# A change to a kernel

A Trainium2 kernel in Tile. Each change is traced through the code before it is run; then its result is given, and at the end why.

## The inputs

From the reference program:

~~~python
D_MODEL = 1024
BATCH = 1
SEQ = 128
DEPTH = 2
DEC_BATCH = 1
DEC_SEQ = 256
PAST_LEN = 128
GRID_W = 64
N_BRANCH = 4
BRANCH_W = 256
RET_HEADS = 4
RET_DK = 64
RET_DV = 64
S5_GROUPS = 16
S5_GROUP_CH = 16
S5_STATE = 64
GLA_HEADS = 4
GLA_DK = 32
GLA_DV = 64
GLA_RANK = 16
GLA_TAU = 16.0
NA_HEADS = 4
NA_DH = 64
NA_WIN_H = 8
NA_WIN_W = 16
D_FF = 4 * D_MODEL
CHUNK = 64
QBLOCK = 128
ROPE_BASE = 10000.0
EPS = 1e-6
IN_SIZES = (RET_HEADS * RET_DK, RET_HEADS * RET_DK, RET_HEADS * RET_DV, RET_HEADS * RET_DV,
            S5_GROUPS * S5_GROUP_CH,
            GLA_HEADS * GLA_DK, GLA_HEADS * GLA_DK, GLA_HEADS * GLA_DV, GLA_HEADS * GLA_DV, 2 * GLA_RANK,
            NA_HEADS * NA_DH, NA_HEADS * NA_DH, NA_HEADS * NA_DH)
D_IN = sum(IN_SIZES)
kernel_name = 'hybrid_diffusion_gated_branch_step'
_first_inputs = setup_inputs
_narrow_inputs = setup_inputs
~~~

The reference program's inputs, by name, type and shape:

~~~text
x_prompt: float32 [1, 128, 1024]
x_sample: float32 [1, 256, 1024]
c: float32 [1, 1024]
cache_na_k: float32 [1, 2, 128, 4, 64]
cache_na_v: float32 [1, 2, 128, 4, 64]
state_ret: float32 [1, 2, 2, 4, 64, 64]
state_s5: float32 [1, 2, 2, 16, 64, 2]
state_gla: float32 [1, 2, 2, 4, 32, 64]
c_ctx: float32 [1024]
w_ada: float32 [2, 1024, 6144]
b_ada: float32 [2, 6144]
g_norm: float32 [2, 4, 1024]
w_in: float32 [2, 1024, 2848]
ret_log_decay: float32 [2, 2, 4]
ret_gn: float32 [2, 256]
s5_lambda_re: float32 [2, 2, 16, 64]
s5_lambda_im: float32 [2, 2, 16, 64]
s5_log_dt: float32 [2, 2, 16]
s5_b_re: float32 [2, 2, 16, 64, 16]
s5_b_im: float32 [2, 2, 16, 64, 16]
s5_c_re: float32 [2, 2, 16, 16, 64]
s5_c_im: float32 [2, 2, 16, 16, 64]
s5_d: float32 [2, 256]
s5_w_glu: float32 [2, 256, 512]
s5_b_glu: float32 [2, 512]
gla_w_gate: float32 [2, 2, 16, 128]
gla_b_gate: float32 [2, 2, 128]
gla_gn: float32 [2, 256]
na_rpb: float32 [2, 4, 15, 31]
w_branch: float32 [2, 4, 256, 1024]
w_merge: float32 [2, 1024, 4096]
b_merge: float32 [2, 4096]
w_out: float32 [2, 1024, 1024]
w_mlp1: float32 [2, 1024, 4096]
w_mlp2: float32 [2, 4096, 1024]
~~~

## The kernel

This version passes the check below. Parts that the changes do not touch are left out, as marked.

~~~python
import math
from contextlib import ExitStack
import numpy as np
import concourse.bacc as bacc
import concourse.bass as bass
from concourse import bass_utils, mybir
from concourse.tile import TileContext
F32 = mybir.dt.float32
F32R = mybir.dt.float32r
I32 = mybir.dt.int32
U8 = mybir.dt.uint8
AF = mybir.ActivationFunctionType
ALU = mybir.AluOpType
ADD, SUB, MUL = ALU.add, ALU.subtract, ALU.mult
D = 1024
NCTX = 128
NLAT = 256
T = NCTX + NLAT
DEPTH = 2
KT = D // 128
FF = 4096
EPS = 1e-6
G = 16
NB = T // 8
GRID_W = 64
_OFF = np.cumsum([0, 256, 256, 256, 256, 256, 128, 128, 256, 256, 32, 256, 256, 256])
O_RQ, O_RK, O_RV, O_RG, O_SU, O_GQ, O_GK, O_GV, O_GG, O_GLR, O_NQ, O_NK, O_NV = [int(o) for o in _OFF[:13]]
C_GN, C_BADA, C_BMRG, C_BGLU, C_RGN, C_GGN, C_GB, C_RLC, C_RLB = 0, 32, 80, 112, 116, 118, 120, 122, 126
NCOL = 134
class Kernel:
    def __init__(self, ctx, tc, d):
        self.tc, self.nc, self.d = tc, tc.nc, d
        ent = ctx.enter_context
        self.sb = ent(tc.tile_pool(name="sb", bufs=1))
        self.ps = ent(tc.tile_pool(name="ps", bufs=1, space=bass.MemoryType.PSUM))
        self.n = 0
        self.stream = []
        self.loaded = []
    def tile(self, tag, shape, dt=F32, bufs=1):
        self.n += 1
        return self.sb.tile(list(shape), dt, tag=tag, name=f"{tag}_{self.n}", bufs=bufs)
    def c1(self, shape=(128, T), dt=F32):
        return self.tile("c1", shape, dt, 6)
    def c3(self, shape, dt=F32):
        return self.tile("c3", shape, dt, 6)
    def mid(self, shape, dt=F32):
        return self.tile("mid", shape, dt, 3)
    def sm(self, shape, dt=F32):
        return self.tile("sm", shape, dt, 12)
    def row(self, tag, dt=F32, shape=(128, 8, T)):
        return self.tile(tag, shape, dt, 1)
    def psum(self, tag, shape, bufs):
        self.n += 1
        return self.ps.tile(list(shape), F32, tag=tag, name=f"{tag}_{self.n}", bufs=bufs)
    def mmps(self, n=T, p=128):
        return self.psum("mm", [p, n], 3)
    def xps(self, n=512, p=128):
        return self.psum("mx", [p, n], 5)
    def split(self, hi, lo, src):
        self.nc.scalar.copy(hi, src)
        self.nc.vector.tensor_tensor(lo, src, hi.bitcast(F32), op=SUB)
    def queue(self, aps):
        self.stream += list(aps)
    def prefetch(self, n):
        nc = self.nc
        while self.stream and len(self.loaded) < n:
            ap = self.stream.pop(0)
            cols = ap.shape[-1]
            wf = self.tile("wf", [128, 1024], bufs=3)
            nc.sync.dma_start(wf[:, :cols], ap)
            wh = self.tile("wh", [128, 1024], F32R, 3)
            wl = self.tile("wl", [128, 1024], F32R, 3)
            self.split(wh[:, :cols], wl[:, :cols], wf[:, :cols])
            self.loaded.append((wh, wl))
    def next_w(self):
        self.prefetch(3)
        return self.loaded.pop(0)
    def mm3(self, out, lh, ll, rh, rl, start, stop):
        mm = self.nc.tensor.matmul
        mm(out, lh, rh, start=start, stop=False)
        mm(out, lh, rl, start=False, stop=False)
        mm(out, ll, rh, start=False, stop=stop)
    def gemm_a(self, out, xs, start=True, stop=True, m=128):
        wh, wl = self.next_w()
        for k, (xh, xl) in enumerate(xs):
            self.mm3(out, wh[:, k * m:(k + 1) * m], wl[:, k * m:(k + 1) * m], xh, xl,
                     start and k == 0, stop and k == len(xs) - 1)
    def load(self, tag, name, shape, dt=F32, eng=None):
        t = self.tile(tag, shape, dt)
        (eng or self.nc.gpsimd).dma_start(t, self.d[name])
        return t
    def constants(self):
# ... lines 93 to 100 left out
        self.gmask = self.tile("gmask", [128, 7, 128], U8)
        nc.scalar.copy(self.gmask, gm)
        self.rope = self.load("rope", "c_rope", [128, 2, NLAT])
        self.ones = self.tile("ones", [128, 128])
        nc.vector.memset(self.ones, 1.0)
        self.sel = self.load("sel", "c_sel", [2, 2, 128], eng=nc.scalar)
        self.negh = self.tile("negh", [128, 12])
        nc.vector.memset(self.negh, -0.5)
        self.glrp = self.tile("glrp", [128, T])
        nc.gpsimd.memset(self.glrp, 0.0)
        self.wgate = self.tile("wgate", [128, 2, 128])
        nc.gpsimd.memset(self.wgate, 0.0)
    def exp_acc(self, out, x, n):
        v = self.nc.vector
        kf, r, p, ki = self.sm([128, n]), self.sm([128, n]), self.sm([128, n]), self.sm([128, n], I32)
        v.tensor_scalar(kf, x, 1.0 / math.log(2.0), 12582912.0, op0=MUL, op1=ADD)
        v.tensor_scalar(kf, kf, 12582912.0, -126.0, op0=SUB, op1=ALU.max)
        v.tensor_scalar(kf, kf, 127.0, None, op0=ALU.min)
        v.scalar_tensor_tensor(r, kf, -0.693359375, x, op0=MUL, op1=ADD)
# ... lines 120 to 127 left out
    def cmul(self, eng, ore, oim, are, aim, bre, bim, shape, neg_im=False):
        m = [self.c1(shape) for _ in range(4)]
        eng.tensor_tensor(m[0], are, bre, op=MUL)
        eng.tensor_tensor(m[1], aim, bim, op=MUL)
        eng.tensor_tensor(m[2], are, bim, op=MUL)
        eng.tensor_tensor(m[3], aim, bre, op=MUL)
        eng.tensor_tensor(ore, m[0], m[1], op=SUB)
        eng.tensor_tensor(oim, m[2], m[3], op=ADD)
        if neg_im:
            eng.tensor_scalar(oim, oim, -1.0, None, op0=MUL)
    def s5_setup(self):
# ... lines 139 to 145 left out
        dt, xr, xi, e = (self.tile(f"s5t{i}", sh) for i in range(4))
# ... lines 147 to 151 left out
        v.tensor_scalar(q, xi, 1.0 / (2 * math.pi), 12582912.0, op0=MUL, op1=ADD)
        v.tensor_scalar(q, q, 12582912.0, None, op0=SUB)
        c1, c2 = 6.28125, 1.93500518798828125e-3
        v.scalar_tensor_tensor(r, q, -c1, xi, op0=MUL, op1=ADD)
# ... lines 156 to 169 left out
        for _ in range(2):
# ... lines 171 to 190 left out
        coef = self.tile("s5coef", [128, 2, n])
# ... lines 192 to 196 left out
        v.tensor_tensor(d2, nr, lim, op=MUL)
        v.tensor_tensor(a1, a1, d2, op=SUB)
        v.tensor_tensor(coef[:, 1], a1, den, op=MUL)
        mu = self.tile("s5mu", [128, 2, 2, n])
# ... lines 201 to 204 left out
        pw = self.tile("s5pw", [128, 2, n, 9])
        pv = self.tile("s5pv", [128, 2, n, 8])
# ... lines 207 to 215 left out
    def s5_tables(self, l, ev, ew):
# ... lines 217 to 233 left out
        for a in range(4):
            vt = self.mid([128, 2, 2, 2, 128])
            for dr in range(2):
                dp = slice(dr * 8 + 2 * a, dr * 8 + 2 * a + 2)
                ldp = slice(l * 16 + dr * 8 + 2 * a, l * 16 + dr * 8 + 2 * a + 2)
                sh = [128, 2, 8, 16]
                vv = self.c3([128, 2, 2, 8, 16])
                self.cmul(ev, vv[:, 0], vv[:, 1],
                          bb[:, 0, dp].unsqueeze(2).to_broadcast(sh), bb[:, 1, dp].unsqueeze(2).to_broadcast(sh),
                          self.s5_pv[:, 0, ldp].unsqueeze(3).to_broadcast(sh),
                          self.s5_pv[:, 1, ldp].unsqueeze(3).to_broadcast(sh), sh)
                ps = self.xps()
                for ri in range(2):
                    for j in range(2):
                        s = 2 * ri + j
                        nc.tensor.transpose(ps[:, s * 128:(s + 1) * 128],
                                            vv[:, ri, j].rearrange("p k h -> p (k h)"), self.ident)
                nc.scalar.copy(vt[:, :, dr], ps.rearrange("p (r j n) -> p r j n", r=2, j=2))
            nc.sync.dma_start(d["s5_vt"][l, a], vt)
        for a in range(4):
            half = a // 2
            w = self.mid([128, 2, 2, 2, 9, 16])
            for dr in range(2):
                dp = slice(dr * 8 + 2 * a, dr * 8 + 2 * a + 2)
                ldp = slice(l * 16 + dr * 8 + 2 * a, l * 16 + dr * 8 + 2 * a + 2)
                sh = [128, 2, 9, 16]
                self.cmul(ew, w[:, 0, dr], w[:, 1, dr],
                          bc[:, 1, 0, dp].unsqueeze(2).to_broadcast(sh), bc[:, 1, 1, dp].unsqueeze(2).to_broadcast(sh),
                          self.s5_pw[:, 0, ldp].unsqueeze(3).to_broadcast(sh),
                          self.s5_pw[:, 1, ldp].unsqueeze(3).to_broadcast(sh), sh, neg_im=True)
            nc.sync.dma_start(d["s5_w"][l, a], w)
            if a % 2 == 0:
                ps = self.xps()
            for j in range(2):
# ... lines 268 to 272 left out
                def wt(ri, dr, lo, hi):
                    return w[:, ri, dr, j, lo:hi].rearrange("p a h -> p (a h)")
                def mm(c, lh, rh, start, stop):
                    nc.tensor.matmul(o[:, c], lh, rh, start=start, stop=stop, tile_position=(0, 32 * pp))
                f, b, z = slice(112, 240), slice(0, 112), slice(112, 128)
                mm(f, lf[0], wt(0, 0, 0, 8), True, False)
                mm(f, lf[1], wt(1, 0, 0, 8), False, False)
                mm(b, lb[0], wt(0, 1, 1, 8), False, False)
                mm(b, lb[1], wt(1, 1, 1, 8), False, False)
                mm(z, lb[0], wt(0, 1, 8, 9), False, False)
                mm(z, lb[1], wt(1, 1, 8, 9), False, True)
            if a % 2 == 1:
                nc.scalar.copy(strip[:, half], ps[:, 0:240])
                nc.vector.tensor_tensor(strip[:, half, 112:128], strip[:, half, 112:128], dg[:, half], op=ADD)
        nc.sync.dma_start(d["s5_strip"][l].rearrange("(a p) n -> p a n", p=128), strip)
    def silu_c(self, outs):
        nc = self.nc
        c, th, s = self.mid([2, D]), self.mid([2, D]), self.mid([2, D])
        nc.scalar.dma_start(c, self.d["c2"])
        nc.scalar.activation(th, c, AF.Tanh, scale=0.5)
        nc.vector.scalar_tensor_tensor(s, th, 1.0, c, op0=ADD, op1=MUL)
        self.cb = outs
        for g in range(2):
            for h in range(2):
                ps = self.xps()
                nc.tensor.matmul(ps, self.sel[:, g], s[:, h * 512:(h + 1) * 512], start=True, stop=True)
                nc.scalar.mul(outs[g][:, h * 512:(h + 1) * 512], ps, 0.5)
    def layer_cols(self, l):
        cols = self.tile("cols", [128, NCOL], bufs=2)
        self.nc.scalar.dma_start(cols, self.d["cols"][l])
        mod = self.tile("mod", [128, 48, 2], bufs=2)
        return cols, mod
    def ada(self, l, cm, first, count):
        nc = self.nc
        cols, mod = cm
        for n in range(first, first + count):
            w = self.tile("wf", [128, D], bufs=3)
            nc.sync.dma_start(w, self.d["w_ada"][l, n])
            for g in range(2):
                o = mod[:, n, g:g + 1]
                j = self.mid([128, D])
                if (2 * n + g) % 3 < 2:
                    nc.vector.scalar_tensor_tensor(j, w, 1.0, self.cb[g], op0=MUL, op1=MUL, accum_out=o)
                else:
                    nc.gpsimd.tensor_tensor(j, w, self.cb[g], op=MUL)
                    nc.scalar.activation(j, j, AF.Copy, accum_out=o)
        fs = slice(first, first + count)
        b = cols[:, C_BADA + first:C_BADA + first + count].unsqueeze(2).to_broadcast([128, count, 2])
        nc.vector.tensor_tensor(mod[:, fs], mod[:, fs], b, op=ADD)
    def mod_scale(self, tag, part, gn, plus1, half):
        v = self.nc.vector
        o = self.tile(tag, [128, 8, 2], bufs=2)
        gb = self.cols[:, C_GN + 8 * gn:C_GN + 8 * gn + 8].unsqueeze(2).to_broadcast([128, 8, 2])
        v.scalar_tensor_tensor(o, self.mod[:, 8 * part:8 * part + 8], 1.0 if plus1 else 0.0, gb, op0=ADD, op1=MUL)
        if half:
            v.tensor_scalar(o, o, 0.5, None, op0=MUL)
        return o
    def sumsq(self, acc, src, scale=1.0):
        sq = self.tile("nacc", [128, T], bufs=2) if acc is None else self.c1()
        self.nc.scalar.activation(sq, src, AF.Square, scale=scale)
        if acc is None:
            return sq
        self.nc.vector.tensor_tensor(acc, acc, sq, op=ADD)
        return acc
    def rstd_rows(self, acc):
        nc = self.nc
        ps = self.xps()
# ... lines 340 to 351 left out
    def apply_norm(self, acc, scale, shift):
# ... lines 353 to 356 left out
        for k in range(KT):
# ... lines 358 to 361 left out
            self.split(hh[:, k], hl[:, k], h)
            hs.append((hh[:, k], hl[:, k]))
        return hs
    def residual(self, m, acc):
        nc = self.nc
        rb = self.rstd_rows(acc)
        acc = None
        for k in range(KT):
            u = self.c1()
            e = (nc.vector, nc.gpsimd) if k % 2 == 0 else (nc.gpsimd, nc.vector)
            e[0].tensor_tensor(u, m[:, k], rb, op=MUL)
            e[1].tensor_tensor(self.x[:, k], self.x[:, k], u, op=ADD)
            acc = self.sumsq(acc, self.x[:, k])
        return acc
    def gate_silu(self, o, hs):
        nc = self.nc
        for i in range(2):
            ps = self.mmps()
            self.gemm_a(ps, hs)
            th = self.c1()
            nc.scalar.activation(th, ps, AF.Tanh, scale=0.5)
            nc.vector.scalar_tensor_tensor(o[:, i], th, 1.0, ps, op0=ADD, op1=MUL)
    def gemm_v(self, o, hs):
        nc = self.nc
        ps = [self.mmps(256) for _ in range(3)]
# ... lines 387 to 397 left out
    def put_branch(self, br, i, y):
        if self.brh is None:
            self.brh, self.brl = self.row("rE", F32R), self.row("rX", F32R)
        self.split(self.brh[:, 2 * br + i], self.brl[:, 2 * br + i], y)
# ... lines 402 to 425 left out
            nc.vector.scalar_tensor_tensor(xc[:, i], xc[:, i], gn[:, i:i + 1], gate[:, i], op0=MUL, op1=MUL)
        for i in range(2):
            self.put_branch(br, i, xc[:, i])
    def s5_in(self, l, hs):
        nc, d = self.nc, self.d
        for half in range(2):
            ps = self.mmps()
            self.gemm_a(ps, hs)
            su = self.c1([128, 8, NB])
            nc.scalar.copy(su.rearrange("p k c -> p c k"), ps.rearrange("p (c k) -> p c k", k=8))
            nc.scalar.dma_start(d["s5_u"][l, half * 128:(half + 1) * 128], su.rearrange("p k c -> p (k c)"))
        self.u8 = self.c3([128, G, NB])
        src = d["s5_u"][l].rearrange("(g h) (k c) -> k h g c", h=16, k=8)
        for k in range(8):
            nc.gpsimd.dma_start(self.u8[16 * k:16 * k + 16], src[k])
    def s5_scan(self, l):
        nc, d, g = self.nc, self.d, self.nc.gpsimd
        vx = self.row("rC", shape=(128, 2, 2, 16, NB))
        vs, xs = vx[:, 0], vx[:, 1]
        for a in range(4):
            vt = self.mid([128, 2, 2, 2, 128])
            nc.sync.dma_start(vt, d["s5_vt"][l, a])
            ps = self.xps()
            pv = ps[:, 0:8 * NB].rearrange("p (j d r c) -> p j d r c", j=2, d=2, r=2)
            for j in range(2):
                for dr in range(2):
                    for ri in range(2):
                        for par in range(2):
                            r = slice(64 * par, 64 * par + 64)
                            nc.tensor.matmul(pv[r, j, dr, ri], vt[:, ri, dr, j, r], self.u8[:, 4 * a + 2 * j + par],
                                             start=True, stop=True)
            for ri in range(2):
                f0, b0 = slice(2 * a, 2 * a + 2), slice(8 + 2 * a, 10 + 2 * a)
                nc.scalar.copy(vs[:, ri, f0], pv[:, :, 0, ri])
                nc.scalar.copy(vs[:, ri, b0, 0:16], pv[:, :, 1, ri, 15::-1])
                nc.scalar.copy(vs[:, ri, b0, 16:48], pv[:, :, 1, ri, 47:15:-1])
        xbd = self.row("rB", shape=(128, 2, 2, 16, NB))
        g.memset(xbd, 0.0)
        fin = self.sm([128, 2, 16])
        ls = slice(l * 16, l * 16 + 16)
        mu = self.s5_mu
        for ri in range(2):
            g.memset(xs[:, ri, :, 0:1], 0.0)
            g.tensor_copy(xs[:, ri, :, 16], self.s5_x0[:, ri, ls])
        for s in range(31):
            ns = 2 if s < 16 else 1
            c0 = slice(s, s + 17, 16) if ns == 2 else slice(16 + s, 17 + s)
            c1 = slice(s + 1, s + 18, 16) if ns == 2 else slice(17 + s, 18 + s)
            sh = [128, 2, 16, ns]
            p, q = self.sm(sh), self.sm(sh)
            xi = xs[:, :, :, c0]
            g.tensor_tensor(p, xi, mu[:, 0, :, ls].unsqueeze(3).to_broadcast(sh), op=MUL)
            for ri in range(2):
                g.tensor_tensor(q[:, ri], xi[:, 1 - ri], mu[:, 1, ri, ls].unsqueeze(2).to_broadcast([128, 16, ns]), op=MUL)
            g.tensor_tensor(p, p, vs[:, :, :, c0], op=ADD)
            if s == 15:
                g.tensor_tensor(fin, p[:, :, :, 0], q[:, :, :, 0], op=ADD)
                g.tensor_tensor(xs[:, :, :, 32], p[:, :, :, 1], q[:, :, :, 1], op=ADD)
            else:
                g.tensor_tensor(xs[:, :, :, c1], p, q, op=ADD)
        nc.gpsimd.dma_start(d["o_s5"][l], fin)
        for par in range(2):
            r = slice(64 * par, 64 * par + 64)
            for ri in range(2):
                nc.scalar.copy(xbd[r, par, ri, 0:8], xs[r, ri, 0:8])
                nc.scalar.copy(xbd[r, par, ri, 8:16, 0:16], xs[r, ri, 8:16, 15::-1])
                nc.scalar.copy(xbd[r, par, ri, 8:16, 16:48], xs[r, ri, 8:16, 47:15:-1])
        self.xbd = xbd
    def s5_out(self, l):
        nc, d = self.nc, self.d
        v = nc.vector
        y = self.c3([128, G, NB])
        ksrc = d["s5_strip"][l].rearrange("(g h) n -> h g n", h=16)
        for pp in range(2):
            mk = self.mid([128, 8, 128])
            for k in range(8):
                nc.sync.dma_start(mk[16 * k:16 * k + 16], ksrc[:, 8 * pp:8 * pp + 8, (7 - k) * 16:(7 - k) * 16 + 128])
            ps = self.xps()
            for aa in range(2):
                w = self.mid([128, 2, 2, 2, 9, 16])
                nc.sync.dma_start(w, d["s5_w"][l, 2 * pp + aa])
                for j in range(2):
                    pair = 4 * pp + 2 * aa + j
                    c = 2 * (2 * aa + j) * NB
                    for par in range(2):
                        nc.tensor.matmul(ps[:, c + par * NB:c + (par + 1) * NB], mk[:, 4 * aa + 2 * j + par],
                                         self.u8[:, 2 * pair + par], start=par == 0, stop=False)
                    for dr in range(2):
                        tt = slice(1, 9) if dr == 0 else slice(0, 8)
                        for ri in range(2):
                            nc.tensor.matmul(ps[:, c:c + 2 * NB], w[:, ri, dr, j, tt].rearrange("p a h -> p (a h)"),
                                             self.xbd[:, :, ri, dr * 8 + pair, :], start=False, stop=dr == 1 and ri == 1)
            nc.scalar.copy(y[:, 8 * pp:8 * pp + 8], ps[:, 0:8 * NB].rearrange("p (g c) -> p g c", c=NB))
        dst = d["s5_y"][l].rearrange("(g h) (k c) -> k h g c", h=16, k=8)
        for k in range(8):
            nc.gpsimd.dma_start(dst[k], y[16 * k:16 * k + 16])
        yt = self.c3([128, 2, T])
        nc.gpsimd.dma_start(yt, d["s5_y"][l].rearrange("(a p) n -> p a n", p=128))
        u = self.c3([128, 2, T])
        v.tensor_tensor(u, yt, yt, op=MUL)
        v.tensor_scalar(u, u, 0.044715, 1.0, op0=MUL, op1=ADD)
        v.tensor_tensor(u, u, yt, op=MUL)
        nc.scalar.activation(u, u, AF.Tanh, scale=math.sqrt(2.0 / math.pi))
        v.scalar_tensor_tensor(u, u, 1.0, yt, op0=ADD, op1=MUL)
        ge = self.c3([128, 2, T])
        for a in range(2):
            nc.scalar.mul(ge[:, a].rearrange("p (c k) -> p k c", k=8), u[:, a].rearrange("p (k c) -> p k c", k=8), 0.5)
        wg = self.mid([128, 2, 512])
        nc.sync.dma_start(wg, d["w_glu"][l])
        for i in range(2):
            pa, pg = self.xps(), self.xps()
            for k in range(2):
                nc.tensor.matmul(pa[:, 0:T], wg[:, k, i * 128:(i + 1) * 128], ge[:, k], start=k == 0, stop=k == 1)
                nc.tensor.matmul(pg[:, 0:T], wg[:, k, 256 + i * 128:256 + (i + 1) * 128], ge[:, k], start=k == 0, stop=k == 1)
            th, a, yb = self.c1(), self.c1(), self.c1()
            nc.scalar.activation(th, pg[:, 0:T], AF.Tanh, scale=0.5, bias=self.bglu_h[:, 2 + i:3 + i])
            nc.scalar.activation(a, pa[:, 0:T], AF.Identity, scale=0.5, bias=self.bglu_h[:, i:i + 1])
            v.scalar_tensor_tensor(yb, th, 1.0, a, op0=ADD, op1=MUL)
            self.put_branch(1, i, yb)
    def gla_in(self, l, hs):
# ... lines 546 to 556 left out
        ps = self.mmps()
        self.gemm_a(ps, hs)
        nc.scalar.mul(self.gq, ps, 32 ** -0.5)
        ps = self.mmps()
        self.gemm_a(ps, hs)
        nc.scalar.copy(self.gk, ps)
        ps = self.mmps(T, 32)
        self.gemm_a(ps, hs, m=32)
# ... lines 565 to 580 left out
        for dr in range(2):
            nc.vector.tensor_tensor(la[:, dr, :, 1:129], la[:, dr, :, 1:129],
                                    az[:, dr].rearrange("p (a b) -> p a b", b=128), op=SUB)
        nc.vector.tensor_tensor_scan(cum, rs, la.rearrange("p a b c -> p (a b c)"), 0.0, MUL, ADD)
    def gla_mix(self, l):
        nc = self.nc
        V, P = nc.vector, nc.gpsimd
# ... lines 588 to 593 left out
        cols = [slice(0, 128), slice(0, 128), slice(128, 256)]
        def grams(kx, dst):
            for i in range(3):
                ps = self.xps()
                nc.tensor.matmul(ps, kx[:, i * 128:(i + 1) * 128], qbd[:, :, i * 128:(i + 1) * 128], start=True, stop=True)
                dst(i, ps.rearrange("p (h n) -> p h n", n=128))
        for h in range(4):
            r = slice(32 * h, 32 * h + 32)
            nc.scalar.copy(qbd[r, h], q[r])
        grams(k, lambda i, ps: nc.scalar.mul(st[:, i, :, cols[i]], ps, 2.0))
        for lv in range(7):
            s = 1 << lv
            nb = 64 // s
            sh = [128, 3, nb, s]
            ex = self.c3([128, 2, T])
            e5 = ex.rearrange("p a (i b f s) -> p a i b f s", i=3, f=2, s=s)
            fi = cum[:, 0, :, 1:129].rearrange("p i (b f s) -> p i b f s", f=2, s=s)
            eb = cum[:, 1, :, 0:128].rearrange("p i (b f s) -> p i b f s", f=2, s=s)
            fm = fi[:, :, :, 0, s - 1:s].to_broadcast(sh)
            em = eb[:, :, :, 1, 0:1].to_broadcast(sh)
            P.tensor_tensor(e5[:, 0, :, :, 0], fm, fi[:, :, :, 0], op=SUB)
            P.tensor_tensor(e5[:, 0, :, :, 1], eb[:, :, :, 1], em, op=SUB)
            P.tensor_tensor(e5[:, 1, :, :, 1], fi[:, :, :, 1], fm, op=SUB)
            P.tensor_tensor(e5[:, 1, :, :, 0], em, eb[:, :, :, 0], op=SUB)
            nc.scalar.activation(ex, ex, AF.Exp, scale=1.0 / 16.0)
            kx = self.c1()
            V.tensor_tensor(kx, k, ex[:, 0], op=MUL)
            for h in range(4):
                r = slice(32 * h, 32 * h + 32)
                V.tensor_tensor(qbd[r, h], q[r], ex[r, 1], op=MUL)
            mk = self.gmask[:, lv].unsqueeze(1).to_broadcast([128, 4, 128])
            grams(kx, lambda i, ps: V.copy_predicated(st[:, i, :, cols[i]], mk, ps))
        sh = [128, 3, 128]
        fi, eb = cum[:, 0, :, 1:129], cum[:, 1, :, 0:128]
        fe = cum[:, 0, :, 128:129].to_broadcast(sh)
        ee = cum[:, 1, :, 128:129].to_broadcast(sh)
        kf, qf = self.c3([128, 2, T]), self.c3([128, 2, T])
        P.tensor_tensor(kf[:, 0].rearrange("p (i s) -> p i s", i=3), fe, fi, op=SUB)
        P.tensor_copy(kf[:, 1].rearrange("p (i s) -> p i s", i=3), eb)
        P.tensor_copy(qf[:, 0].rearrange("p (i s) -> p i s", i=3), fi)
        P.tensor_tensor(qf[:, 1].rearrange("p (i s) -> p i s", i=3), ee, eb, op=SUB)
        nc.scalar.activation(kf, kf, AF.Exp, scale=1.0 / 16.0)
        nc.scalar.activation(qf, qf, AF.Exp, scale=1.0 / 16.0)
        V.tensor_tensor(kf, kf, k.unsqueeze(1).to_broadcast([128, 2, T]), op=MUL)
        V.tensor_tensor(qf, qf, q.unsqueeze(1).to_broadcast([128, 2, T]), op=MUL)
# ... lines 639 to 676 left out
    def ret_table(self, l):
        nc = self.nc
        v = nc.vector
        delta = self.c3([128, 2, 384])
        nc.gpsimd.dma_start(delta, self.d["c_delta"])
        self.rdt = self.row("rA", shape=(128, 4, 384))
        for h in range(4):
            b = [self.cols[:, C_RLB + 4 * dr + h:C_RLB + 4 * dr + h + 1] for dr in range(2)]
            u = self.c1()
            v.tensor_scalar(u, delta[:, 0], b[0], None, op0=MUL)
            v.scalar_tensor_tensor(u, delta[:, 1], b[1], u, op0=MUL, op1=ADD)
            nc.scalar.activation(self.rdt[:, h], u, AF.Exp)
            v.tensor_tensor(self.rdt[:, h, 128:256], self.rdt[:, h, 128:256], self.ident, op=ADD)
    def ret_in(self, hs):
        nc = self.nc
        ft = self.row("rD", shape=(128, 3072))
        f = [ft[:, i * 768:(i + 1) * 768] for i in range(4)]
        self.rq, self.rk = (a.rearrange("p (a n) -> p a n", a=2) for a in f[0:2])
        self.rv = f[2].rearrange("p (a n) -> p a n", a=3)
        self.rg = f[3].rearrange("p (a n) -> p a n", a=2)
        for dst, sc in ((self.rq, 1.0), (self.rk, 0.125)):
            for pr in range(2):
                ps = self.mmps()
                self.gemm_a(ps, hs)
                raw = dst[:, pr]
                nc.scalar.mul(raw, ps, sc)
                pp = self.xps()
                nc.tensor.matmul(pp[:, 0:NLAT], self.perm, raw[:, NCTX:T], start=True, stop=True)
                m, c = self.c1([128, NLAT]), self.c1([128, NLAT])
                nc.vector.tensor_tensor(m, pp[:, 0:NLAT], self.rope[:, 1], op=MUL)
                nc.gpsimd.tensor_tensor(c, raw[:, NCTX:T], self.rope[:, 0], op=MUL)
                nc.vector.tensor_tensor(raw[:, NCTX:T], c, m, op=ADD)
        self.gemm_v(self.rv, hs)
        self.gate_silu(self.rg, hs)
    def ret_mix(self, l):
        nc = self.nc
        V = nc.vector
        v, q, k = self.rv, self.rq, self.rk
        s0 = self.mid([128, 2, 2, 128])
        nc.gpsimd.dma_start(s0, self.d["st_ret"][l])
        updn = self.c3([128, 2, 257])
        nc.gpsimd.dma_start(updn, self.d["c_updn"])
        sc = self.c3([128, 4, 128])
        for par in range(2):
            r = slice(64 * par, 64 * par + 64)
            ps = self.xps(256)
            for pr in range(2):
                nc.tensor.matmul(ps[:, pr * 128:(pr + 1) * 128], k[r, pr, 0:NCTX], q[r, pr, 0:NCTX], start=True, stop=True)
            V.tensor_tensor(sc[:, par::2], ps.rearrange("p (h n) -> p h n", n=128), self.rdt[:, par::2, 128:256], op=MUL)
        sout = self.c1([128, 2, 2, 64])
        o = self.c3([128, 2, T])
        for pr in range(2):
            lg = [self.cols[:, C_RLC + 2 * dr + pr:C_RLC + 2 * dr + pr + 1] for dr in range(2)]
            tb = self.c3([128, 768])
            qt = tb[:, 0:512].rearrange("p (d n) -> p d n", d=2)
            kt = tb[:, 512:768].rearrange("p (d n) -> p d n", d=2)
            nc.scalar.activation(qt[:, 0], updn[:, 0, 1:257], AF.Exp, scale=lg[0])
            nc.scalar.activation(qt[:, 1], updn[:, 1, 0:256], AF.Exp, scale=lg[1])
            nc.scalar.activation(kt[:, 0], updn[:, 1, 129:257], AF.Exp, scale=lg[0])
            nc.scalar.activation(kt[:, 1], updn[:, 0, 0:128], AF.Exp, scale=lg[1])
            nc.gpsimd.tensor_tensor(qt, qt, q[:, pr, NCTX:T].unsqueeze(1).to_broadcast([128, 2, NLAT]), op=MUL)
            nc.gpsimd.tensor_tensor(kt, kt, k[:, pr, 0:NCTX].unsqueeze(1).to_broadcast([128, 2, NCTX]), op=MUL)
            for dr in range(2):
                ps = self.xps(128)
                nc.tensor.transpose(ps, kt[:, dr], self.ident)
                kx = self.c1([128, 128])
                nc.scalar.copy(kx, ps)
                ps = self.xps(128)
                nc.tensor.matmul(ps, kx, v[:, 0, pr * 128:(pr + 1) * 128], start=True, stop=True)
                for par in range(2):
                    r = slice(64 * par, 64 * par + 64)
                    nc.scalar.copy(sout[r, pr, dr], ps[r, 64 * par:64 * par + 64])
            po = self.xps()
            for dr in range(2):
                nc.tensor.matmul(po[:, 128:384], s0[:, pr, dr], qt[:, dr], start=dr == 0, stop=False)
            for par in range(2):
                h = 2 * pr + par
                r = slice(64 * par, 64 * par + 64)
                ps = self.xps()
                for n, i in enumerate((2, 1)):
                    nc.tensor.matmul(ps[:, n * 256:(n + 1) * 256], k[r, pr, i * 128:(i + 1) * 128], q[r, pr, NCTX:T],
                                     start=True, stop=True)
                sl = self.c3([128, 2, NLAT])
                for n in range(2):
                    V.tensor_tensor(sl[:, n], ps[:, n * 256:(n + 1) * 256], self.rdt[:, h, n * 128:n * 128 + 256], op=MUL)
                hv = v[:, :, h * 64:(h + 1) * 64]
                nc.tensor.matmul(po[r, 0:128], hv[:, 0], sc[:, h], start=False, stop=False)
                nc.tensor.matmul(po[r, 128:384], hv[:, 2], sl[:, 0], start=False, stop=False)
                nc.tensor.matmul(po[r, 128:384], hv[:, 1], sl[:, 1], start=False, stop=True)
            nc.scalar.copy(o[:, pr], po[:, 0:T])
        nc.gpsimd.dma_start(self.d["o_ret"][l], sout)
        self.head_norm(o, self.rg, self.rgn_h, 0)
    def na_in(self, l, hs):
        nc = self.nc
        self.nk = self.tile("fa", [128, 2, 512])
        fb = self.tile("fb", [128, 1536])
# ... lines 773 to 786 left out
    def softmax(self, s):
        nc = self.nc
        mx, sm, rs = self.sm([128, 1]), self.sm([128, 1]), self.sm([128, 1])
        nc.vector.tensor_reduce(mx, s, axis=mybir.AxisListType.X, op=ALU.max, negate=True)
        nc.scalar.activation(s, s, AF.Exp, bias=mx, accum_out=sm)
        nc.vector.reciprocal(rs, sm)
        nc.vector.tensor_scalar(s, s, rs, None, op0=MUL)
    def na_mix(self, l):
        nc = self.nc
        V = nc.vector
        q, k, v = self.nq, self.nk, self.nv
        cv = self.sm_cv = self.tile("cv", [128, 256])
        nc.gpsimd.dma_start(cv, self.d["na_v"][l])
        for pr in range(2):
            bias = self.mid([128, 2, 2, 256])
            nc.gpsimd.dma_start(bias, self.d["na_bias"][l, pr])
            po = self.xps()
            for par in range(2):
                h = 2 * pr + par
                r = slice(64 * par, 64 * par + 64)
                pT = self.c3([128, 768])
                ps = self.xps()
                nc.tensor.matmul(ps[:, 0:128], q[r, pr, 0:128], k[r, pr, 0:128], start=True, stop=True)
                s = self.c1([128, 128])
                nc.scalar.copy(s, ps[:, 0:128])
                self.softmax(s)
                pt = self.xps()
                nc.tensor.transpose(pt[:, 0:128], s, self.ident)
                pc = self.c1([128, 128])
                nc.scalar.copy(pc, pt[:, 0:128])
                nc.tensor.matmul(po[r, 0:128], v[:, 0, h * 64:(h + 1) * 64], pc, start=True, stop=True)
                p3 = pT.rearrange("p (a n) -> p a n", a=3)
                for i in range(2):
                    ps = self.xps()
                    nc.tensor.matmul(ps[:, 0:384], q[r, pr, 128 * (i + 1):128 * (i + 2)], k[r, pr, 128:512], start=True, stop=True)
                    s = self.c1()
                    V.tensor_tensor(s[:, 0:256], ps[:, 0:256], bias[:, par, i], op=ADD)
                    nc.scalar.copy(s[:, 256:384], ps[:, 256:384])
                    self.softmax(s)
                    pt = self.xps()
                    for j in range(3):
                        nc.tensor.transpose(pt[:, j * 128:(j + 1) * 128], s[:, j * 128:(j + 1) * 128], self.ident)
                    nc.scalar.copy(p3[:, :, i * 128:(i + 1) * 128], pt[:, 0:384].rearrange("p (a b) -> p a b", b=128))
                for j in range(3):
                    lv = v[:, 1 + j, h * 64:(h + 1) * 64] if j < 2 else cv[:, h * 64:(h + 1) * 64]
                    nc.tensor.matmul(po[r, 128:384], lv, p3[:, j], start=j == 0, stop=j == 2)
            y = self.c1()
            nc.scalar.copy(y, po[:, 0:T])
            self.put_branch(3, pr, y)
    def gates(self, tag, j, hs):
        nc = self.nc
        gt = self.row(tag)
        for e in range(2):
            for n in range(4):
                ps = self.mmps()
                self.gemm_a(ps, hs)
                c = n * 8 + 2 * j + e
                nc.scalar.activation(gt[:, e * 4 + n], ps, AF.Tanh, scale=0.5, bias=self.bmrg_h[:, c:c + 1])
        return gt
    def up(self, dt, gt, mgh, mgl):
        nc = self.nc
        wh, wl = self.next_w()
        us = []
        for n in range(4):
            ps = self.mmps()
            for k in range(2):
                ws = slice((2 * n + k) * 128, (2 * n + k + 1) * 128)
                self.mm3(ps, wh[:, ws], wl[:, ws], self.brh[:, 2 * n + k], self.brl[:, 2 * n + k], k == 0, k == 1)
            u = self.c1()
            nc.vector.scalar_tensor_tensor(u, gt[:, (dt % 2) * 4 + n], 1.0, ps, op0=ADD, op1=MUL)
            us.append(u)
        nc.gpsimd.tensor_tensor(us[0], us[0], us[1], op=ADD)
        nc.gpsimd.tensor_tensor(us[2], us[2], us[3], op=ADD)
        nc.vector.tensor_tensor(us[0], us[0], us[2], op=ADD)
        self.split(mgh[:, dt], mgl[:, dt], us[0])
    def scaled_out(self, m, k, src, gain, scale, acc):
        nc = self.nc
        acc = self.sumsq(acc, src, scale)
        for g, cs in ((0, slice(0, NCTX)), (1, slice(NCTX, T))):
            nc.scalar.activation(m[:, k, cs], src[:, cs], AF.Copy, scale=gain[:, k, g:g + 1])
        return acc
    def layer(self, l, hook):
# ... lines 869 to 873 left out
        self.ggn_h = self._half("ggh", C_GGN, 2)
        a1 = self.mod_scale("ma1", 1, 0, True, False)
        hs = self.apply_norm(self.acc, a1, self.mod[:, 0:8])
        hook("norm1")
        self.s5_in(l, hs)
        self.gla_in(l, hs)
        self.gemm_v(self.gv, hs)
        self.gate_silu(self.gg, hs)
        self.s5_scan(l)
        self.brh, self.brl = None, None
        self.na_in(l, hs)
        self.gla_mix(l)
        self.s5_out(l)
        self.na_mix(l)
        self.ret_in(hs)
        self.ret_table(l)
        self.ret_mix(l)
        hook("mix")
        gt0 = self.gates("rC", 0, hs)
        gt1 = self.gates("rD", 1, hs)
        mgh, mgl = self.row("rA", F32R), self.row("rB", F32R)
        self.up(0, gt0, mgh, mgl)
        self.up(1, gt0, mgh, mgl)
        gt2 = self.gates("rC", 2, hs)
        self.up(2, gt1, mgh, mgl)
        self.up(3, gt1, mgh, mgl)
        gt3 = self.gates("rD", 3, hs)
        self.up(4, gt2, mgh, mgl)
        self.up(5, gt2, mgh, mgl)
        self.up(6, gt3, mgh, mgl)
        self.up(7, gt3, mgh, mgl)
        self.x = self.row("rX")
        for k in range(KT):
            nc.sync.dma_start(self.x[:, k], d["x"][k] if l == 0 else d["x_mid"][k])
        g1 = self.mod_scale("mg1", 2, 1, False, True)
        m = self.row("rE")
        acc = None
        mg = [(mgh[:, k], mgl[:, k]) for k in range(KT)]
        for k in range(KT):
            ps = self.mmps()
            self.gemm_a(ps, mg)
            acc = self.scaled_out(m, k, ps, g1, 0.5, acc)
        acc = self.residual(m, acc)
        a2 = self.mod_scale("ma2", 4, 2, True, False)
        hs = self.apply_norm(acc, a2, self.mod[:, 24:32])
        hook("norm3")
        g2 = self.mod_scale("mg2", 5, 3, False, False)
        f = self.row("rE")
        acc = None
        for half in range(2):
            hid = [self.row(t, F32R) for t in ("rA", "rB", "rC", "rD")]
            hh = [(hid[i // 8][:, i % 8], hid[2 + i // 8][:, i % 8]) for i in range(16)]
            for i in range(16):
                ps = self.mmps()
                self.gemm_a(ps, hs)
                rl, sq = self.c1(), self.c1()
                nc.scalar.activation(rl, ps, AF.Relu)
                nc.scalar.activation(sq, rl, AF.Square)
                self.split(hh[i][0], hh[i][1], sq)
                hook("mlp")
            for k in range(KT):
                ps = self.mmps()
                self.gemm_a(ps, hh[0:8], stop=False)
                self.gemm_a(ps, hh[8:16], start=False)
                if half == 0:
                    nc.scalar.copy(f[:, k], ps)
                else:
                    nc.vector.tensor_tensor(f[:, k], f[:, k], ps, op=ADD)
                    acc = self.sumsq(acc, f[:, k])
                    for g, cs in ((0, slice(0, NCTX)), (1, slice(NCTX, T))):
                        nc.scalar.activation(f[:, k, cs], f[:, k, cs], AF.Copy, scale=g2[:, k, g:g + 1])
                hook("mlp")
        self.acc = self.residual(f, acc)
        for k in range(KT):
            nc.sync.dma_start((d["x_mid"] if l < DEPTH - 1 else d["o_x"])[k], self.x[:, k])
    def _half(self, tag, c, n):
        o = self.tile(tag, [128, n], bufs=2)
        self.nc.vector.tensor_scalar(o, self.cols[:, c:c + n], 0.5, None, op0=MUL)
        return o
    def weights(self, l):
        d = self.d
        out = list(d["w_in"][l, i] for i in range(22))
        out.insert(4, d["w_glr"][l])
        mrg = [d["w_merge"][l, i] for i in range(32)]
        br = [d["w_branch"][l, i] for i in range(8)]
        out += mrg[0:16] + br[0:2] + mrg[16:24] + br[2:4] + mrg[24:32] + br[4:8]
        out += [d["w_out"][l, i] for i in range(8)]
        for half in range(2):
            out += [d["w_mlp1"][l, half * 16 + i] for i in range(16)]
            out += [d["w_mlp2"][l, half, k, s] for k in range(8) for s in range(2)]
        return out
    def run(self):
        nc, d = self.nc, self.d
        self.wq = [None] * DEPTH
        self.constants()
        cb = self.row("rD", shape=(128, 2, D))
        self.silu_c([cb[:, 0], cb[:, 1]])
        cm = [self.layer_cols(l) for l in range(DEPTH)]
        self.x = self.row("rX")
        for k in range(KT):
            nc.scalar.dma_start(self.x[:, k], d["x"][k])
        self.ada(0, cm[0], 0, 16)
        acc = None
        for k in range(KT):
            acc = self.sumsq(acc, self.x[:, k])
        self.acc = acc
        self.s5_setup()
        for l in range(DEPTH):
            self.stream += self.weights(l)
        for l in range(DEPTH):
            self.cols, self.mod = cm[l]
            todo = []
            def hook(where):
                if l == 0 and where == "norm1":
                    self.s5_tables(0, nc.vector, nc.gpsimd)
                    self.ada(0, cm[0], 16, 32)
                if l == 0 and where == "norm3":
                    todo.extend(range(48))
                    self.silu_c([self.tile("fa", [128, D]), self.tile("fb", [128, 1536])[:, 0:D]])
                if l == 0 and where == "mlp" and todo:
                    n = todo.pop(0)
                    self.ada(1, cm[1], n, 1)
                    if n == 16:
                        self.s5_tables(1, nc.gpsimd, nc.gpsimd)
            self.layer(l, hook)
def body(tc, d):
    with ExitStack() as ctx:
        dram = ctx.enter_context(tc.tile_pool(name="dram", bufs=1, space=bass.MemoryType.DRAM))
        for k, s in SCRATCH.items():
            d[k] = dram.tile(list(s), F32, tag=k, name=k)
        Kernel(ctx, tc, d).run()
def _blocks(w):
    k, n = w.shape
    return np.ascontiguousarray(w.reshape(k // 128, 128, n // 128, 128).transpose(2, 1, 0, 3)).reshape(n // 128, 128, k)
def _consts():
    f = np.float32
    c = {}
    eye = np.eye(128, dtype=f)
# ... lines 1012 to 1016 left out
    fr = np.arange(128)
    part = np.where(fr % 32 < 16, fr + 16, fr - 16)
    perm[part, fr] = 1.0
    c["c_perm"] = perm
    t = np.arange(NLAT)
    inv = (10000.0 ** (-np.arange(16, dtype=f) / 16)).astype(f)
    pos = np.where((fr % 64 < 32)[:, None], (t // GRID_W)[None], (t % GRID_W)[None]).astype(f)
    ang = pos * inv[fr % 16][:, None]
    sgn = np.where(fr % 32 < 16, -1.0, 1.0).astype(f)
    c["c_rope"] = np.ascontiguousarray(np.stack([np.cos(ang), np.sin(ang) * sgn[:, None]], 1).astype(f))
    x = np.arange(384)[None] - 128 - np.arange(128)[:, None]
# ... lines 1028 to 1040 left out
def _bias_index():
    t = np.arange(NLAT)
    r, c = t // GRID_W, t % GRID_W
    cs = np.clip(c - 8, 0, GRID_W - 16)
    ok = (c[None] >= cs[:, None]) & (c[None] < cs[:, None] + 16)
    ri = r[None] - r[:, None] + 7
    ci = np.clip(c[None] - c[:, None] + 15, 0, 30)
    return np.where(ok, ri * 31 + ci, 15 * 31)
def layout(i):
    f = np.float32
# ... lines 1051 to 1055 left out
    L = DEPTH
    def colz(v):
        return v.reshape(-1, 128).T
# ... lines 1059 to 1072 left out
    def tok(w):
        return w.reshape(2, 4, 128, 256).transpose(0, 2, 1, 3).reshape(2, 128, 1024)
    def wi(l, o, n):
        return i["w_in"][l][:, o:o + n]
    win = []
    for l in range(L):
        fm = lambda o, n: list(_blocks(np.ascontiguousarray(wi(l, o, n))))
        tm = lambda o: list(tok(np.ascontiguousarray(wi(l, o, 256))))
        win.append(np.stack(fm(O_SU, 256) + fm(O_GQ, 128) + fm(O_GK, 128) + tm(O_GV) + fm(O_GG, 256)
                            + fm(O_NQ, 256) + fm(O_NK, 256) + tm(O_NV)
                            + fm(O_RQ, 256) + fm(O_RK, 256) + tm(O_RV) + fm(O_RG, 256)))
    a["w_in"] = np.stack(win)
    a["w_glr"] = np.stack([np.ascontiguousarray(
# ... lines 1086 to 1098 left out
    def st(v):
        return v.reshape(L, 2, 8, 2, 64).transpose(3, 4, 0, 1, 2).reshape(128, L * 16)
# ... lines 1101 to 1131 left out
OUTS = {
# ... lines 1133 to 1135 left out
SCRATCH = {
    "x_mid": (KT, 128, T), "s5_u": (DEPTH, 256, T), "s5_y": (DEPTH, 256, T), "s5_strip": (DEPTH, 256, 240),
    "s5_vt": (DEPTH, 4, 128, 2, 2, 2, 128), "s5_w": (DEPTH, 4, 128, 2, 2, 2, 9, 16),
}
def unlayout(r):
    y = r["o_x"].reshape(D, T).T
    nk = r["o_nk"].transpose(0, 3, 2, 1).reshape(DEPTH, NCTX, 4, 64)
    nv = r["o_nv"].reshape(DEPTH, NCTX, 4, 64)
    ret = r["o_ret"].reshape(DEPTH, 2, 64, 2, 2, 64).transpose(0, 4, 3, 1, 2, 5).reshape(DEPTH, 2, 4, 64, 64)
    s5 = r["o_s5"].reshape(DEPTH, 2, 64, 2, 2, 8).transpose(0, 4, 5, 1, 2, 3).reshape(DEPTH, 2, 16, 64, 2)
    gl = r["o_gla"].reshape(DEPTH, 2, 4, 32, 4, 64)
    gl = np.stack([gl[:, :, h, :, h] for h in range(4)], 2)
    c = np.ascontiguousarray
    return (c(y[None, :NCTX]), c(y[None, NCTX:]), c(nk[None]), c(nv[None]), c(ret[None]), c(s5[None]), c(gl[None]))
def kernel(**inputs):
    a = layout(inputs)
    nc = bacc.Bacc("TRN2", target_bir_lowering=False, num_devices=1)
    d = {}
    for k, v in a.items():
        d[k] = nc.dram_tensor(k, list(v.shape), mybir.dt.from_np(v.dtype), kind="ExternalInput").ap()
    for k, s in OUTS.items():
        d[k] = nc.dram_tensor(k, list(s), F32, kind="ExternalOutput").ap()
# ... lines 1158 to 1164 left out
~~~

## The check

Each version is built for the chip and then run in the instruction-level simulator with its race detector on. The run must end, and the outputs must be finite and agree with the reference within bounds. A version can fail by a data race, a semaphore race, a deadlock, NaN or inf, wrong values, a read of memory that it has not written, or a refusal by the build. The simulator fills memory that was never written with NaN and refuses most reads of bytes that still belong to an earlier tile. Tile gives a tile its slot at its first write; tiles of one tag take their slots in the order in which the code first writes them, while other ready work may be reordered; a deadlock over slots is found when the kernel is built.

## Change 1, to the kernel above

~~~diff
--- before.py
+++ after.py
@@ -36,6 +36,8 @@
         self.n = 0
         self.stream = []
         self.loaded = []
+        self.background = []
+        self.rate = 3
     def tile(self, tag, shape, dt=F32, bufs=1):
         self.n += 1
         return self.sb.tile(list(shape), dt, tag=tag, name=f"{tag}_{self.n}", bufs=bufs)
@@ -74,7 +76,18 @@
             self.loaded.append((wh, wl))
     def next_w(self):
         self.prefetch(3)
+        for _ in range(self.rate):
+            self.step()
         return self.loaded.pop(0)
+    def step(self):
+        while self.background:
+            try:
+                return next(self.background[0])
+            except StopIteration:
+                self.background.pop(0)
+    def drain(self, job):
+        while job in self.background:
+            self.step()
     def mm3(self, out, lh, ll, rh, rl, start, stop):
         mm = self.nc.tensor.matmul
         mm(out, lh, rh, start=start, stop=False)
@@ -250,6 +263,7 @@
                                             vv[:, ri, j].rearrange("p k h -> p (k h)"), self.ident)
                 nc.scalar.copy(vt[:, :, dr], ps.rearrange("p (r j n) -> p r j n", r=2, j=2))
             nc.sync.dma_start(d["s5_vt"][l, a], vt)
+            yield
         for a in range(4):
             half = a // 2
             w = self.mid([128, 2, 2, 2, 9, 16])
@@ -284,6 +298,7 @@
             if a % 2 == 1:
                 nc.scalar.copy(strip[:, half], ps[:, 0:240])
                 nc.vector.tensor_tensor(strip[:, half, 112:128], strip[:, half, 112:128], dg[:, half], op=ADD)
+            yield
         nc.sync.dma_start(d["s5_strip"][l].rearrange("(a p) n -> p a n", p=128), strip)
     def silu_c(self, outs):
         nc = self.nc
@@ -316,6 +331,7 @@
                 else:
                     nc.gpsimd.tensor_tensor(j, w, self.cb[g], op=MUL)
                     nc.scalar.activation(j, j, AF.Copy, accum_out=o)
+            yield
         fs = slice(first, first + count)
         b = cols[:, C_BADA + first:C_BADA + first + count].unsqueeze(2).to_broadcast([128, count, 2])
         nc.vector.tensor_tensor(mod[:, fs], mod[:, fs], b, op=ADD)
@@ -437,7 +453,7 @@
         self.u8 = self.c3([128, G, NB])
         src = d["s5_u"][l].rearrange("(g h) (k c) -> k h g c", h=16, k=8)
         for k in range(8):
-            nc.gpsimd.dma_start(self.u8[16 * k:16 * k + 16], src[k])
+            nc.sync.dma_start(self.u8[16 * k:16 * k + 16], src[k])
     def s5_scan(self, l):
         nc, d, g = self.nc, self.d, self.nc.gpsimd
         vx = self.row("rC", shape=(128, 2, 2, 16, NB))
@@ -518,9 +534,9 @@
             nc.scalar.copy(y[:, 8 * pp:8 * pp + 8], ps[:, 0:8 * NB].rearrange("p (g c) -> p g c", c=NB))
         dst = d["s5_y"][l].rearrange("(g h) (k c) -> k h g c", h=16, k=8)
         for k in range(8):
-            nc.gpsimd.dma_start(dst[k], y[16 * k:16 * k + 16])
+            nc.sync.dma_start(dst[k], y[16 * k:16 * k + 16])
         yt = self.c3([128, 2, T])
-        nc.gpsimd.dma_start(yt, d["s5_y"][l].rearrange("(a p) n -> p a n", p=128))
+        nc.sync.dma_start(yt, d["s5_y"][l].rearrange("(a p) n -> p a n", p=128))
         u = self.c3([128, 2, T])
         v.tensor_tensor(u, yt, yt, op=MUL)
         v.tensor_scalar(u, u, 0.044715, 1.0, op0=MUL, op1=ADD)
@@ -611,10 +627,10 @@
             eb = cum[:, 1, :, 0:128].rearrange("p i (b f s) -> p i b f s", f=2, s=s)
             fm = fi[:, :, :, 0, s - 1:s].to_broadcast(sh)
             em = eb[:, :, :, 1, 0:1].to_broadcast(sh)
-            P.tensor_tensor(e5[:, 0, :, :, 0], fm, fi[:, :, :, 0], op=SUB)
-            P.tensor_tensor(e5[:, 0, :, :, 1], eb[:, :, :, 1], em, op=SUB)
-            P.tensor_tensor(e5[:, 1, :, :, 1], fi[:, :, :, 1], fm, op=SUB)
-            P.tensor_tensor(e5[:, 1, :, :, 0], em, eb[:, :, :, 0], op=SUB)
+            V.tensor_tensor(e5[:, 0, :, :, 0], fm, fi[:, :, :, 0], op=SUB)
+            V.tensor_tensor(e5[:, 0, :, :, 1], eb[:, :, :, 1], em, op=SUB)
+            V.tensor_tensor(e5[:, 1, :, :, 1], fi[:, :, :, 1], fm, op=SUB)
+            V.tensor_tensor(e5[:, 1, :, :, 0], em, eb[:, :, :, 0], op=SUB)
             nc.scalar.activation(ex, ex, AF.Exp, scale=1.0 / 16.0)
             kx = self.c1()
             V.tensor_tensor(kx, k, ex[:, 0], op=MUL)
@@ -885,6 +901,7 @@
         self.gla_mix(l)
         self.s5_out(l)
         self.na_mix(l)
+        hook("ret")
         self.ret_in(hs)
         self.ret_table(l)
         self.ret_mix(l)
@@ -930,7 +947,6 @@
                 nc.scalar.activation(rl, ps, AF.Relu)
                 nc.scalar.activation(sq, rl, AF.Square)
                 self.split(hh[i][0], hh[i][1], sq)
-                hook("mlp")
             for k in range(KT):
                 ps = self.mmps()
                 self.gemm_a(ps, hh[0:8], stop=False)
@@ -942,7 +958,7 @@
                     acc = self.sumsq(acc, f[:, k])
                     for g, cs in ((0, slice(0, NCTX)), (1, slice(NCTX, T))):
                         nc.scalar.activation(f[:, k, cs], f[:, k, cs], AF.Copy, scale=g2[:, k, g:g + 1])
-                hook("mlp")
+        hook("end")
         self.acc = self.residual(f, acc)
         for k in range(KT):
             nc.sync.dma_start((d["x_mid"] if l < DEPTH - 1 else d["o_x"])[k], self.x[:, k])
@@ -972,7 +988,8 @@
         self.x = self.row("rX")
         for k in range(KT):
             nc.scalar.dma_start(self.x[:, k], d["x"][k])
-        self.ada(0, cm[0], 0, 16)
+        for _ in self.ada(0, cm[0], 0, 16):
+            pass
         acc = None
         for k in range(KT):
             acc = self.sumsq(acc, self.x[:, k])
@@ -982,19 +999,22 @@
             self.stream += self.weights(l)
         for l in range(DEPTH):
             self.cols, self.mod = cm[l]
-            todo = []
             def hook(where):
                 if l == 0 and where == "norm1":
-                    self.s5_tables(0, nc.vector, nc.gpsimd)
-                    self.ada(0, cm[0], 16, 32)
+                    for _ in self.s5_tables(0, nc.vector, nc.gpsimd):
+                        pass
+                    self.background.append(self.ada(0, cm[0], 16, 32))
+                if l == 0 and where == "ret":
+                    while self.background:
+                        self.step()
                 if l == 0 and where == "norm3":
-                    todo.extend(range(48))
+                    self.rate = 1
                     self.silu_c([self.tile("fa", [128, D]), self.tile("fb", [128, 1536])[:, 0:D]])
-                if l == 0 and where == "mlp" and todo:
-                    n = todo.pop(0)
-                    self.ada(1, cm[1], n, 1)
-                    if n == 16:
-                        self.s5_tables(1, nc.gpsimd, nc.gpsimd)
+                    self.background.append(self.ada(1, cm[1], 0, 48))
+                    self.background.append(self.s5_tables(1, nc.gpsimd, nc.gpsimd))
+                if l == 0 and where == "end":
+                    while self.background:
+                        self.step()
             self.layer(l, hook)
 def body(tc, d):
     with ExitStack() as ctx:
~~~

### Trace

1. The hunks in order.
   - `__init__`: adds the list `background` and `rate = 3`.
   - `next_w`: after `prefetch(3)` it calls `step()` `rate` times, then pops. `step` and `drain` are new.
   - `s5_tables`: yields after each `a` of both loops (tags mid, c3, c1; PSUM tag mx).
   - `ada`: yields after each `n` (tags wf and mid; tile `mod`).
   - `s5_in`, `s5_out`: the DMAs of `u8`, `s5_y` and `yt` move from gpsimd to sync.
   - `gla_mix`: four subtractions into `ex` move from P to V.
   - `layer`: a hook "ret" before `ret_in`, no "mlp" hooks, a hook "end" before the last `residual`.
   - `run`: the first `ada` is looped to its end, and the `hook` body is rewritten.

2. Does every generator run to its end, including the code after the last yield? `for _ in self.ada(0, cm[0], 0, 16): pass` runs 16 trips and then the bias add. `step` catches `StopIteration`, pops, and tries the next job in the same call. For `ada(0, cm[0], 16, 32)` the first 32 `next` calls stop at yields, and the 33rd issues the bias add and ends. The `while self.background: self.step()` loops end only on an empty list. The final `s5_strip` store, after the last yield, is issued in the same manner.

3. Layer 0, first background job: who reads `mod[:, 16:48]`, and when? `ma1` reads part 1 (columns 8 to 15) and the shift reads 0:8; both come from the synchronous job. `mg1` reads part 2 (16:24) after "ret", `ma2` part 4 and `mg2` part 5 later still. The weight order gives 2 calls in `s5_in`, 3 in `gla_in`, 2 for the GLA `gemm_v` and 2 for `gate_silu`: 9 calls, 27 steps. Steps 28 to 33 fall in the first two calls of `na_in`. The job therefore ends there, and "ret" finds the list empty.

4. Its operand `self.cb` is the tile of tag "rD", `cb = self.row("rD", shape=(128, 2, D))`, with one slot. Could another rD tile be written while the job still reads it? The printed rows before `ret_in` are `vx` on rC, `xbd` on rB, and `brh`/`brl` on rE/rX. `ret_in` takes rD after "ret", when the job is done. Rows taken in `gla_in` and `na_in` are left out. A row rD written in `gla_in` would wait for a release that needs later `ada` trips, and those trips share wf with the weight stream. That would be a slot cycle, but no printed line shows such a row. Rows in `gla_mix` come after step 33 and cannot matter.

5. Tag wf, 3 slots. `prefetch` fills `wf`, then the split reads it and writes `wh`/`wl`. In steady state two pairs stay loaded and one is in use; the new pair takes the slot freed by the previous GEMM, which was issued earlier. The `ada` trips follow with `w = self.tile("wf", ...)`, each read by its own two products. First writes in code order each depend only on earlier GEMMs or earlier products. No later instruction is needed for a release, so this ring cannot close on itself.

6. Tag mid, 3 slots: each `ada` trip writes `j` twice, and each is dead after its product or `accum_out` copy. The printed callers of `next_w` (`s5_in`, `gate_silu`, `ret_in`, `gates`, `up`, the `w_out` loop, the MLP) hold no mid across the call. Whether `gla_in` or `na_in` does is not printed.

7. Layer 0, second batch. "norm3" sets `rate = 1`, `silu_c` fills fa and the first 1024 columns of fb, and two jobs are queued. The MLP makes, per half, 16 calls plus 8·2 calls, so 64 in all. Calls 1 to 48 yield inside `ada`. Call 49 issues the bias add, pops and runs table trip a=0; calls 50 to 56 reach the eighth yield; call 57 issues the strip store. "end" finds nothing left. fa and fb are next written by layer 1's `na_in`, after all reads of `cb`.

8. What do the tables hold across yields? In the second loop `ps = self.xps()` is allocated at even `a` and copied out at odd `a`, so one mx bank of 5 stays open across a yield. Between those yields the MLP issues only `mmps` tiles, tag mm, in other banks. Each quadrant's first matmul in that bank has `start=True` over its own 32-column tile position. The interleaved GEMM starts clear only their own bank, since the Trainium skill limits the clearing to one 2 KiB bank by quadrants written. So partial sums survive, as do the MLP's own sums across its two `gemm_a` calls.

9. c1, 6 slots: `cmul` takes four and finishes them inside one trip; the MLP takes `rl` and `sq` after `gemm_a` returns. Four and two never exceed six unless the tables keep more than two c1 tiles, which four simultaneous `cmul` tiles already exclude. c3 and mid have no other user in the MLP. The tags of `bb`, `bc`, `dg` and `strip` are left out.

10. Scratch order. `s5_vt`, `s5_w` and `s5_strip` of layer 0 are still written in full at "norm1", before `s5_scan` and `s5_out`. Those of layer 1 are issued by call 57, before `layer(1)`. All are DRAM pool tiles, whose accesses Tile tracks.

11. The sync DMAs. `s5_u` is stored from the scalar queue, then `u8` is loaded from sync; `s5_y` is stored and then `yt` loaded, both on sync. The skill says that one queue does not order a write before a dependent read; the ordering here comes from Tile's completion waits on the tracked DRAM tiles. All operands are F32, so there is no cast, and plain copies suit HWDGE. The u8 load waits for GEMMs whose weights were loaded earlier, so the sync queue has no cycle.

12. The four subtractions on V. At lv=0: nb=64, s=1, shape [128, 3, 64, 1]; at lv=3: [128, 3, 8, 8]; at lv=6: [128, 3, 1, 64]. Three free dimensions are already used on V by `cmul` with `ev = nc.vector` at [128, 2, 8, 16]. All operands are SBUF F32 from partition 0. The four outputs tile `ex` fully: both `a` values, both `f` values. The Exp then reads written bytes only.

13. Closures: `hook` reads `l`, 1 in the second pass, so no branch fires there; `rate` 1 with an empty list does nothing. `ada` takes `cm` as an argument, so `self.mod` does not matter. `drain` is never called.

14. Weighing. No printed line gives a failure. The riskiest new access is the deferred read of `cb` on rD, closed on the printed lines by the 33rd step falling in `na_in`, ahead of `ret_in`. What remains is a possible slot cycle through an unseen tag in `gla_in` or `na_in`. The forecast is a pass.

Verdict before the run: it passes the check (chance of passing: 77 in 100).

### Result

The version passed the check.

## Why change 1 passed

A near version deadlocked:

~~~text
DeadlockException: Deadlock detected!
Tile rD_625_2493 (needed by I-2532, InstActivation from kernel.py::716) is waiting for a slot of tag 'rD' of pool 'sb' (bufs=1); all of that tag's slots are held by rD_13_93.
Tile mm_656_2631 (needed by I-2645, InstMatmult from kernel.py::91) is waiting for a slot of tag 'mm' of pool 'ps' (bufs=3); all of that tag's slots are held by mm_626_2494, mm_636_2540, mm_646_2586.
Tile rX_992_4501 (needed by I-4502, InstDMACopy from kernel.py::922) is waiting for a slot of tag 'rX' of pool 'sb' (bufs=1); all of that tag's slots are held by rX_514_2128.
[cut]
~~~

From that version to this one:

~~~diff
--- before.py
+++ after.py
@@ -38,4 +38,5 @@
         self.loaded = []
         self.background = []
+        self.rate = 3
     def tile(self, tag, shape, dt=F32, bufs=1):
         self.n += 1
@@ -76,5 +77,6 @@
     def next_w(self):
         self.prefetch(3)
-        self.step()
+        for _ in range(self.rate):
+            self.step()
         return self.loaded.pop(0)
     def step(self):
@@ -900,4 +902,5 @@
         self.s5_out(l)
         self.na_mix(l)
+        hook("ret")
         self.ret_in(hs)
         self.ret_table(l)
@@ -917,5 +920,4 @@
         self.up(6, gt3, mgh, mgl)
         self.up(7, gt3, mgh, mgl)
-        hook("out")
         self.x = self.row("rX")
         for k in range(KT):
@@ -1003,8 +1005,9 @@
                         pass
                     self.background.append(self.ada(0, cm[0], 16, 32))
-                if l == 0 and where == "out":
+                if l == 0 and where == "ret":
                     while self.background:
                         self.step()
                 if l == 0 and where == "norm3":
+                    self.rate = 1
                     self.silu_c([self.tile("fa", [128, D]), self.tile("fb", [128, 1536])[:, 0:D]])
                     self.background.append(self.ada(1, cm[1], 0, 48))
~~~

The weakest place is tag rD, one slot. `cb = self.row("rD", shape=(128, 2, D))` is read by every trip of `self.ada(0, cm[0], 16, 32)`, and `ret_in` takes rD anew. The rule comes from the message: a new tile waits until the old one is released, so all reads of `cb` must be able to run first.

The weight order puts 15 `next_w` calls before `ret_in`. The job needs 33 steps. With `for _ in range(self.rate):` at 3 it ends in the eleventh call, inside `na_in`; `hook("ret")` drains it in any case before rD is written.

The near version stepped once per call, so 15 trips came before `ret_in` and the sixteenth in its first call. Its drain at "out" came far too late. The message fits: the activation writing rD (likely `nc.scalar.mul(raw, ps, sc)`) waits for rD_13, likely `cb`. Three mm tiles then stay unread and the fourth GEMM has no slot. Likely the weight buffers fill behind it, so the remaining `ada` trips, which share wf with the weights, get no slot and never free `cb`. The rX wait likely follows from that.

On a chip. No chip run of this version is shown, and a pass in the simulator leaves that open.

The trace in hindsight. The forecast was right, by the right cause. Step 3's count and step 4's wf cycle decided it: 9 calls give 27 steps, calls ten and eleven give 28 to 33. Step 9 is false: "c3 and mid have no other user in the MLP". `ada` takes `j = self.mid([128, D])` twice a trip, 96 tiles over the 48 trips of the MLP; no harm follows, since that job ends before the tables start. Its c1 count also names the wrong tiles: the tables run in calls 49 to 57, in the second half's `for k in range(KT):` loop, where `rl` and `sq` of the hidden loop are not taken and `sumsq` takes one c1 tile for each k after the first. The 64 calls and the finish at call 57 in step 7 recount correctly. Steps 4, 6 and 9 left doubts on unseen lines: an rD row in `gla_in`, a mid tile held across a call, the tags of `bb`, `bc`, `dg` and `strip`. The pass settles these for the check.

To carry over. When work is spread over later calls as a generator, count its steps against the calls that precede the next first write of each one-slot tile it still reads, and check whether its remaining trips share a ring with the instructions that would wait.
